# A change to a kernel

A Trainium2 kernel in Tile for eight cores. Each change is traced through the code before it is run; then its result is given, and at the end why.

## The inputs

From the reference program:

~~~python
D_MODEL = 2048
BATCH = 1
SEQ = 256
DEPTH = 1
ATTN_WIDTH = D_MODEL // 2
CONV_WIDTH = D_MODEL - ATTN_WIDTH
D_MIX = ATTN_WIDTH + CONV_WIDTH
DIFF_HEAD_DIM = 64
N_DIFF_HEADS = ATTN_WIDTH // (2 * DIFF_HEAD_DIM)
CONV_KERNEL = 31
Q_BLOCK = 128
PEER_HEADS = 8
PEER_KEYS = 128
N_EXPERTS = PEER_KEYS * PEER_KEYS
PEER_TOPK = 16
PEER_KEY_DIM = 256
PEER_TOK_BLOCK = 64
EPS = 1e-6
IN_COLS = 3 * ATTN_WIDTH + 2 * CONV_WIDTH
kernel_name = "hybrid_diffattn_conformer_peer_block"
_drawn_inputs = setup_float32
def setup_float32(seed: int = 0) -> dict:
    key = jax.random.key(0)
    ks = jax.random.split(key, 24)
    D = D_MODEL
    f32 = jnp.float32
    nrm = lambda k, shape, s: jax.random.normal(k, shape, f32) * s
    gain = lambda k, shape: 1.0 + nrm(k, shape, 0.05)
    return {
        "x": nrm(ks[0], (BATCH, SEQ, D), 1.0),
        "c": nrm(ks[1], (BATCH, D), 1.0),
        "w_ada": nrm(ks[2], (DEPTH, D, 6 * D), 0.2 * D ** -0.5),
        "b_ada": nrm(ks[3], (DEPTH, 6 * D), 0.01),
        "g_pre_mix": gain(ks[4], (DEPTH, D)),
        "g_post_mix": gain(ks[5], (DEPTH, D)),
        "g_pre_ffn": gain(ks[6], (DEPTH, D)),
        "g_post_ffn": gain(ks[7], (DEPTH, D)),
        "w_in": nrm(ks[8], (DEPTH, D, IN_COLS), D ** -0.5),
        "lambda_q1": nrm(ks[9], (DEPTH, DIFF_HEAD_DIM), 0.1),
        "lambda_k1": nrm(ks[10], (DEPTH, DIFF_HEAD_DIM), 0.1),
        "lambda_q2": nrm(ks[11], (DEPTH, DIFF_HEAD_DIM), 0.1),
        "lambda_k2": nrm(ks[12], (DEPTH, DIFF_HEAD_DIM), 0.1),
        "g_subln": gain(ks[13], (DEPTH, 2 * DIFF_HEAD_DIM)),
        "conv_w": nrm(ks[14], (DEPTH, CONV_KERNEL, CONV_WIDTH), CONV_KERNEL ** -0.5),
        "conv_b": nrm(ks[15], (DEPTH, CONV_WIDTH), 0.01),
        "conv_ln_g": gain(ks[16], (DEPTH, CONV_WIDTH)),
        "conv_ln_b": nrm(ks[17], (DEPTH, CONV_WIDTH), 0.01),
        "w_out": nrm(ks[18], (DEPTH, D_MIX, D), D_MIX ** -0.5),
        "peer_wq": nrm(ks[19], (DEPTH, D, PEER_HEADS * PEER_KEY_DIM), D ** -0.5),
        "peer_k1": nrm(ks[20], (DEPTH, PEER_KEYS, PEER_KEY_DIM // 2), (PEER_KEY_DIM // 2) ** -0.5),
        "peer_k2": nrm(ks[21], (DEPTH, PEER_KEYS, PEER_KEY_DIM // 2), (PEER_KEY_DIM // 2) ** -0.5),
        "peer_u": nrm(ks[22], (DEPTH, N_EXPERTS, D), D ** -0.5),
        "peer_v": nrm(ks[23], (DEPTH, N_EXPERTS, D), (PEER_HEADS * PEER_TOPK) ** -0.5),
    }
def setup_float32(seed=0):
    import zlib
    import numpy as np
    out = dict(_drawn_inputs(seed))
    spreads = {}
    factors = {'g_pre_mix': 3.672,
     'g_post_mix': 4.355,
     'g_post_ffn': 8.0,
     'lambda_q1': 8.0,
     'lambda_k1': 8.0,
     'lambda_k2': 31.777,
     'g_subln': 5.113,
     'conv_b': 8.0,
     'conv_ln_g': 5.733,
     'conv_ln_b': 8.0,
     'lambda_q2': 2.778}
    for name, (base, spread) in spreads.items():
        noise = np.random.default_rng([zlib.crc32(name.encode()), seed]).standard_normal(out[name].shape)
        drawn = base * np.exp(spread * noise) if base else spread * noise
        out[name] = __import__('jax').numpy.asarray(drawn.astype(out[name].dtype))
    for name, factor in factors.items():
        out[name] = (out[name] * factor).astype(out[name].dtype)
    return out
def setup_inputs():
    return {k: jnp.asarray(v).astype(jnp.bfloat16) for k, v in setup_float32(0).items()}
~~~

## The kernel

This version passes the check below. Parts that the changes do not touch are left out, as marked.

~~~python
import contextlib
import numpy as np
from concourse import bass, mybir
F32 = mybir.dt.float32
BF = mybir.dt.bfloat16
U32 = mybir.dt.uint32
ACT = mybir.ActivationFunctionType
ALU = mybir.AluOpType
AX = mybir.AxisListType
GROUPS = [list(range(8))]
EPS = 1e-6
LAMBDA_INIT = 0.8 - 0.6 * 1.0
NV = 9
NT = 20
U_EARLY, U_MID = 3, 12
CORES = ("core_a", "core_b", "hbm")
TT = range(2)
def input_shard_spec():
    last2 = (None, CORES)
    return {
        "w_ada": (None, CORES, None),
        "c": last2,
        "g_post_mix": last2,
        "g_pre_ffn": last2,
        "g_post_ffn": last2,
        "conv_w": (None, None, CORES),
        "conv_b": last2,
        "conv_ln_g": last2,
        "conv_ln_b": last2,
        "w_out": (None, None, CORES),
        "peer_wq": (None, None, CORES),
        "peer_u": (None, CORES, None),
        "peer_v": (None, CORES, None),
    }
class Exchange:
    def __init__(self, tc, outs):
        self.ctx = tc.collective(replica_groups=GROUPS, shared_outs=outs, sems=len(outs))
        self.cc = self.ctx.__enter__()
        self.n = 0
    def send(self, out, in_, pattern, form="repeat"):
        sem = self.cc.sems[self.n]
        self.n += 1
        inc = self.cc.remote_dma_broadcast_einops(out, in_, remote_sem=sem, **{form: pattern})
        self.cc.wait_inc(sem, inc, acquire=[out])
    def close(self):
        self.ctx.__exit__(None, None, None)
def kernel(tc, ins, outs):
# ... lines 48 to 50 left out
    bulk = []
    def pace(ins_, depth=2, after=None):
        if len(bulk) >= depth:
            tc.add_manual_dep(ins_.ins, bulk[-depth].ins.name, dep, reason="pace")
        if after is not None:
            tc.add_manual_dep(ins_.ins, after.ins.name, dep, reason="keep the queue clear for an exchange")
        bulk.append(ins_)
    def bulk_load(out, in_, depth=2, after=None):
        pace(sp.dma_start(out=out, in_=in_), depth, after)
    with contextlib.ExitStack() as st:
        K = st.enter_context(tc.sbuf_pool(name="keep", bufs=1))
        W = st.enter_context(tc.sbuf_pool(name="work", bufs=1))
        PS = st.enter_context(tc.psum_pool(name="ps", bufs=2))
        st.enter_context(tc.manual_schedule())
        def u4(shape, dt, name):
            return K.tile(list(shape), dt, name=name, tag="u4", bufs=16)
        def v4(shape, dt, name):
            return K.tile(list(shape), dt, name=name, tag="v4", bufs=NV)
        def o4(shape, dt, name):
            return K.tile(list(shape), dt, name=name, tag="o4", bufs=4)
        def w1(name, shape=(128, 256), dt=F32):
            return W.tile(list(shape), dt, name=name, tag="w1", bufs=10)
        def w2(name, shape=(128, 2, 256), dt=F32):
            return W.tile(list(shape), dt, name=name, tag="w2", bufs=5)
        def small(name, n=2, dt=F32):
            return K.tile([128, n], dt, name=name)
        def psum(tag, shape=(128, 512), dt=F32):
            return PS.tile(list(shape), dt, name=tag, bufs={"tr": 2, "mm": 4, "gg": 2}[tag])
        ident_f = K.tile([128, 128], F32, name="ident_f")
# ... lines 80 to 82 left out
        rowsA = K.tile([128, 128], BF, name="rowsA")
        rowsB = K.tile([128, 128], BF, name="rowsB")
        v.memset(rowsA[:], 0.0)
        v.memset(rowsB[:], 0.0)
        r128 = lambda ap: ap.rearrange("o (r q) -> (o r) q", q=128)
        ada_v = ins["w_ada"][0].rearrange("(k p) n -> p k n", p=128)
        def ada_load(i, start):
            pair = []
            for k in range(2):
                a = v4([128, 2048], BF, "ada")
                start(out=a[:], in_=ada_v[:, k, 2048 * i : 2048 * (i + 1)])
                pair.append(a)
            return pair
        adaA = [ada_load(i, sp.dma_start) for i in range(2)]
        s.dma_start(out=rowsA[48:50, :], in_=r128(ins["c"][:, :]))
        s.dma_start(out=rowsA[0:32, :], in_=r128(ins["b_ada"][:, 0:4096]))
        s.dma_start(out=rowsA[32:48, :], in_=r128(ins["g_pre_mix"][:, :]))
        x_nat = [u4([128, 2048], BF, "x_nat") for _ in TT]
        for tt in TT:
            sp.dma_start(out=x_nat[tt][:], in_=ins["x"][0, 128 * tt : 128 * tt + 128, :])
        pid = sp.partition_id()
# ... lines 104 to 111 left out
        ident_b = K.tile([128, 128], BF, name="ident_b")
        v.tensor_copy(ident_b[:], ident_f[:])
        ones_f = K.tile([128, 128], F32, name="ones_f")
        v.memset(ones_f[:], 1.0)
        brow = K.tile([1, 4], F32, name="brow")
        v.memset(brow[:], 0.0)
        upad = W.tile([128, 286], F32, name="upad")
        v.memset(upad[:, 0:30], 0.0)
        uhl = W.tile([128, 2, 288], BF, name="uhl")
        v.memset(uhl[:, :, 0:30], 0.0)
        def rsqrt(out, in_, scale, tmp):
            v.tensor_scalar(tmp, in_, scale, EPS, ALU.mult, ALU.add)
            s.activation(tmp, tmp, ACT.Sqrt)
            v.reciprocal(out, tmp)
        def rsqrt_newton(out, in_, scale, tmp):
            v.tensor_scalar(in_, in_, scale, EPS, ALU.mult, ALU.add)
            v.tensor_scalar(out.bitcast(U32), in_.bitcast(U32), 1, None, ALU.logical_shift_right)
            v.tensor_scalar(out.bitcast(U32), out.bitcast(U32), -1.0, float(0x5F3759DF), ALU.mult, ALU.add)
            for _ in range(3):
                v.tensor_tensor(tmp, out, out, ALU.mult)
                v.scalar_tensor_tensor(tmp, tmp, -0.5, in_, ALU.mult, ALU.mult)
                v.scalar_tensor_tensor(out, tmp, 1.5, out, ALU.add, ALU.mult)
        def bcast(cols, ps):
            for i, c_ in enumerate(cols):
                pe.matmul(ps[:, 128 * i : 128 * i + 128], c_.to_broadcast([128, 128]), ident_f[:], start=True, stop=True)
            return ps
        tp = psum("tr", (128, 128), BF)
        pe.transpose(tp[:], rowsA[:], ident_b[:])
        vecA = K.tile([128, 64], F32, name="vecA")
        v.tensor_copy(vecA[:], tp[:, 0:64])
        sig = small("sig")
        s.activation(sig[:], vecA[:, 48:50], ACT.Tanh, scale=0.5)
        v.tensor_scalar(sig[:], sig[:], 0.5, 0.5, ALU.mult, ALU.add)
        cs = small("cs")
        v.tensor_tensor(cs[:], sig[:], vecA[:, 48:50], ALU.mult)
        chl = K.tile([128, 2, 2], BF, name="chl")
        v.tensor_copy(chl[:, :, 0], cs[:])
        v.tensor_tensor(chl[:, :, 1], cs[:], chl[:, :, 0], ALU.subtract)
        def ada_mm(ps, cb0, a):
            for cb in range(16):
                for k in range(2):
                    pe.matmul(ps[:, cb0 + cb, :], a[k][:, 128 * cb : 128 * cb + 128], chl[:, k, :],
                              start=(k == 0), stop=(k == 1))
        mp1 = psum("mm", (128, 32, 2))
        ada_mm(mp1, 0, adaA[0])
        ada_mm(mp1, 16, adaA[1])
        m1p = small("m1p", 32)
        m1r = v.tensor_reduce(m1p[:], mp1[:], AX.X, ALU.add)
        m1g = K.tile([128, 8, 32], F32, name="m1g")
        ex = Exchange(tc, [m1g[:]])
        ex.send(m1g[:], m1p[:], "R p f -> S p R f")
        ex.close()
        win = {}
        win_v = ins["w_in"][0].rearrange("(k p) n -> p k n", p=128)
        for j in (4, 3, 0, 1, 2):
            win[j] = v4([128, 16, 128], BF, "win")
            bulk_load(win[j][:], win_v[:, :, bass.ds(pid * 128 + 1024 * j, 128)], after=m1r)
        g.dma_start(out=rowsB[39:41, :], in_=r128(ins["g_post_ffn"][:, :]))
        g.dma_start(
            out=rowsB[41:49, :],
# ... lines 172 to 174 left out
        lamv = K.tile([1, 4, 64], BF, name="lamv")
# ... lines 176 to 181 left out
        ssx = small("ssx")
        for tt in TT:
            junk = K.tile([128, 2048], BF, name="junk", tag="h2")
            s.activation(junk[:], x_nat[tt][:], ACT.Square, accum_out=ssx[:, tt : tt + 1])
        xT = [u4([128, 8, 256], BF, "xT") for _ in range(2)]
        def x_transpose(q):
            tp = psum("tr", (128, 4, 256), BF)
            for i in range(4):
                for tt in TT:
                    pe.transpose(tp[:, i, 128 * tt : 128 * tt + 128],
                                 x_nat[tt][:, 128 * (4 * q + i) : 128 * (4 * q + i + 1)], ident_b[:])
            v.tensor_copy(xT[q // 2][:, 4 * (q % 2) : 4 * (q % 2) + 4, :], tp[:])
        x_transpose(0)
        x_transpose(1)
# ... lines 196 to 198 left out
        gs = small("gs", 16)
        v.scalar_tensor_tensor(gs[:], mod1[:, 16:32], 1.0, vecA[:, 32:48], ALU.add, ALU.mult)
        hh = K.tile([128, 16, 2, 258], BF, name="hh", tag="b16")
        v.tensor_copy(hh[:, :, 0, 256], mod1[:, 0:16])
        v.tensor_tensor(hh[:, :, 0, 257], mod1[:, 0:16], hh[:, :, 0, 256], ALU.subtract)
        x_transpose(2)
        x_transpose(3)
        xd = lambda d: xT[d // 8][:, d % 8, :]
        for d in range(16):
            if d % 4 == 3:
                g.tensor_scalar(hh[:, d, 0, 0:256], xd(d), gs[:, d : d + 1], None, ALU.mult)
            else:
                s.activation(hh[:, d, 0, 0:256], xd(d), ACT.Copy, scale=gs[:, d : d + 1])
            v.scalar_tensor_tensor(hh[:, d, 1, 0:256], xd(d), gs[:, d : d + 1], hh[:, d, 0, 0:256], ALU.mult, ALU.subtract)
        rx, rtmp = small("rx"), small("rtmp")
        ssq = small("ssq")
        v.tensor_copy(ssq[:], ssx[:])
        rsqrt_newton(rx[:], ssq[:], 1.0 / 2048, rtmp[:])
        rel = K.tile([128, 384], F32, name="rel")
        ks = [slice(0, 128), slice(128, 384)]
        for tt in TT:
# ... lines 220 to 231 left out
        x_own = K.tile([128, 2, 256], BF, name="x_own")
# ... lines 233 to 236 left out
        k12 = K.tile([128, 2, 128], BF, name="k12")
        sp.dma_start(out=k12[:, 0, :], in_=ins["peer_k1"][0])
        sp.dma_start(out=k12[:, 1, :], in_=ins["peer_k2"][0])
        UT = {}
        uv = ins["peer_u"][0]
        def u_load(b):
            UT[b] = u4([128, 16, 128], BF, "ut")
            pace(sp.dma_start_transpose(out=UT[b][:], in_=uv[128 * b : 128 * b + 128, :]))
        for b in range(U_EARLY):
            u_load(b)
        def w256(name):
            out = []
            for i in range(2):
                w_ = v4([128, 8, 256], BF, name)
                bulk_load(w_[:], ins[name][0, 1024 * i : 1024 * i + 1024, :].rearrange("(k p) n -> p k n", p=128))
                out.append(w_)
            return out
        def proj_t(j):
            ps = psum("mm", (128, 258))
            for d in range(16):
                pe.matmul(ps[:], win[j][:, d, :], hh[:, d, 0, :], start=(d == 0), stop=False, skip_group_check=True)
                pe.matmul(ps[:, 0:256], win[j][:, d, :], hh[:, d, 1, 0:256], start=False, stop=(d == 15), skip_group_check=True)
            return ps
        def evac(ps, name):
            b_ = W.tile([128, 1], F32, name="pb", bufs=5)
            v.tensor_reduce(b_[:], ps[:, 256:258], AX.X, ALU.add)
            t_ = w1(name)
            v.tensor_tensor(t_[:], ps[:, 0:256], rb[:], ALU.mult)
            return t_, b_
        gate_ps = proj_t(4)
        rbp = bcast([rx[:, 0:1], rx[:, 1:2]], psum("gg", (128, 256)))
        rb = K.tile([128, 256], F32, name="rb")
        s.copy(rb[:], rbp[:])
        tp = psum("tr", (128, 128), BF)
        pe.transpose(tp[:], rowsB[:], ident_b[:])
        vec = K.tile([128, 64], F32, name="vec")
# ... lines 273 to 283 left out
        v.tensor_scalar(gt_[:], gt_[:], 0.5, 0.5, ALU.mult, ALU.add)
        a_ps = proj_t(3)
        at_, ab_ = evac(a_ps, "at_")
        v.scalar_tensor_tensor(upad[:, 30:286], at_[:], ab_[:], gt_[:], ALU.add, ALU.mult)
# ... lines 288 to 308 left out
        qT = qt_
        s.activation(qT[:], qt_[:], ACT.Identity, bias=qb_[:])
        k_ps = proj_t(1)
        yc = w2("yc")
        v.tensor_tensor(yc[:, 0, :], cps[:], last[0][:], ALU.add)
        s.activation(yc[:, 1, :], yc[:, 0, :], ACT.Square)
        ps = psum("gg", (128, 4))
        for tt in TT:
# ... lines 317 to 320 left out
        csg = K.tile([128, 8, 4], F32, name="csg")
# ... lines 322 to 325 left out
        m2g = K.tile([128, 8, 6], F32, name="m2g")
        xsg = K.tile([128, 8, 6], F32, name="xsg")
        h2 = K.tile([128, 2, 8, 2, 256], BF, name="h2", tag="h2")
        ex = Exchange(tc, [csg[:], yg[1, 0][:], yg[1, 1][:], m2g[:], yg[0, 0][:], yg[0, 1][:], xsg[:], h2[:, 0], h2[:, 1]])
        ex.send(csg[:], cst[:], "R p f -> S p R f")
        wout = w256("w_out")
        ada2 = [ada_load(i + 2, bulk_load) for i in range(2)]
        lp = K.tile([1, 2, 64], F32, name="lp")
        v.tensor_tensor(lp[:], lamv[:, 0:4:2, :], lamv[:, 1:4:2, :], ALU.mult)
        ls = K.tile([1, 2], F32, name="ls")
        v.tensor_reduce(ls[:], lp[:], AX.X, ALU.add)
        s.activation(ls[:], ls[:], ACT.Exp)
        v.tensor_scalar(brow[:, 0:1], ls[:, 0:1], ls[:, 1:2], LAMBDA_INIT, ALU.subtract, ALU.add)
        ps = psum("tr", (128, 4))
        pe.matmul(ps[:], ones_f[0:1, :], brow[:], start=True, stop=True)
        core = small("core", 4)
        v.tensor_copy(core[:], ps[:])
        neg_lam = small("neg_lam", 1)
        v.tensor_scalar(neg_lam[:], core[:, 0:1], -1.0, None, ALU.mult)
        gsub = small("gsub", 1)
        v.tensor_scalar(gsub[:], vec[:, 34:35], 1.0 - LAMBDA_INIT, None, ALU.mult)
        v.tensor_scalar(rel[:], rel[:], core[:, 1:2], None, ALU.mult)
        kt_, kb_ = evac(k_ps, "kt_")
        kT = kt_
        s.activation(kT[:], kt_[:], ACT.Identity, bias=kb_[:])
        sps = [psum("gg", (128, 384)), psum("mm", (128, 384))]
        v_ps = proj_t(2)
        for m in range(2):
            for tt in TT:
                pe.matmul(sps[m][:, ks[tt]], qT[64 * m : 64 * m + 64, 128 * tt : 128 * tt + 128],
                          kT[64 * m : 64 * m + 64, 0 : 128 * (tt + 1)], start=True, stop=True)
        sc = [w2("sc", (128, 384)) for _ in range(2)]
        mx, z_ = K.tile([128, 2, 2], F32, name="mx"), K.tile([128, 2, 2], F32, name="z_")
        for m in range(2):
            v.scalar_tensor_tensor(sc[m][:], sps[m][:], 0.125, rel[:], ALU.mult, ALU.add)
        for m in range(2):
            for tt in TT:
                v.tensor_reduce(mx[:, tt, m : m + 1], sc[m][:, ks[tt]], AX.X, ALU.max, negate=True)
        for m in range(2):
            for tt in TT:
                s.activation(sc[m][:, ks[tt]], sc[m][:, ks[tt]], ACT.Exp, bias=mx[:, tt, m : m + 1], accum_out=z_[:, tt, m : m + 1])
        vt_, vb_ = evac(v_ps, "vt_")
        s.activation(vt_[:], vt_[:], ACT.Identity, bias=vb_[:])
        ct = K.tile([128, 2, 2], F32, name="ct")
        v.tensor_reduce(ct[:].rearrange("p a b -> p (a b)"), csg[:].rearrange("p r f -> p f r"), AX.X, ALU.add)
        mean = small("mean")
        v.tensor_scalar(mean[:], ct[:, :, 0], 1.0 / 1024, None, ALU.mult)
        var = small("var")
        v.tensor_tensor(var[:], mean[:], mean[:], ALU.mult)
        v.scalar_tensor_tensor(var[:], ct[:, :, 1], 1.0 / 1024, var[:], ALU.mult, ALU.subtract)
        crs = small("crs")
        rsqrt_newton(crs[:], var[:], 1.0, rtmp[:])
        nmr = small("nmr")
        v.scalar_tensor_tensor(nmr[:], mean[:], -1.0, crs[:], ALU.mult, ALU.mult)
        b12 = psum("mm", (128, 2, 256))
        bcast([crs[:, 0:1], crs[:, 1:2]], b12[:, 0, :])
        bcast([nmr[:, 0:1], nmr[:, 1:2]], b12[:, 1, :])
        tp = psum("tr", (128, 2, 128))
        for tt in TT:
            pe.transpose(tp[:, tt, :], vt_[:, 128 * tt : 128 * tt + 128], ident_f[:])
        vv = w1("vv", (128, 2, 128))
        s.copy(vv[:], tp[:])
        yn = w1("yn")
        v.tensor_tensor(yn[:], yc[:, 0, :], b12[:, 0, :], ALU.mult)
        v.tensor_tensor(yn[:], yn[:], b12[:, 1, :], ALU.add)
# ... lines 391 to 395 left out
        yhl = {k: K.tile([128, 256], BF, name=f"yhl{k[0]}{k[1]}") for k in yg}
        def send_y(src, y):
            v.tensor_copy(yhl[src, 0][:], y)
            ex.send(yg[src, 0][:], yhl[src, 0][:], "R p t -> S p R t")
            v.tensor_tensor(yhl[src, 1][:], y, yhl[src, 0][:], ALU.subtract)
            ex.send(yg[src, 1][:], yhl[src, 1][:], "R p t -> S p R t")
        send_y(1, ys[:])
        dummy = K.tile([1, 1], F32, name="dummy")
# ... lines 404 to 406 left out
        for tt in TT:
            v.tensor_scalar(sc[0][:, ks[tt]], sc[0][:, ks[tt]], z_[:, tt, 0:1], None, ALU.mult)
        for tt in TT:
            v.scalar_tensor_tensor(sc[0][:, ks[tt]], sc[1][:, ks[tt]], z_[:, tt, 1:2], sc[0][:, ks[tt]], ALU.mult, ALU.add)
        tp = psum("tr", (128, 3, 128))
        for i in range(3):
            pe.transpose(tp[:, i, :], sc[0][:, 128 * i : 128 * i + 128], ident_f[:])
        aT = W.tile([128, 3, 128], F32, name="aT")
# ... lines 415 to 418 left out
        for tt in TT:
            for kb in range(tt + 1):
                pe.matmul(op[:, tt, :], aT[:, tt + kb, :], vv[:, kb, :], start=(kb == 0), stop=(kb == tt))
        ada_mm(mp2, 16, ada2[1])
        ada2.append(ada_load(4, bulk_load))
        wq = w256("peer_wq")
        so, ro, to = small("so"), small("ro"), small("to")
        jo = w1("jo", (128, 2, 128))
        for tt in TT:
            s.activation(jo[:, tt, :], op[:, tt, :], ACT.Square, accum_out=so[:, tt : tt + 1])
        rsqrt(ro[:], so[:], 1.0 / 128, to[:])
        on = w1("on", (128, 2, 128))
        tp = psum("tr", (128, 2, 128))
        for tt in TT:
# ... lines 433 to 436 left out
        def m2_cols(out, ps, q):
            v.tensor_reduce(out, ps[:, 16 * q : 16 * q + 16, :].rearrange("p (s j) h -> p s j h", j=2), AX.X, ALU.add)
        send_y(0, ya[:])
        ada_mm(mp2, 32, ada2[2])
        m2p = K.tile([128, 8, 6], F32, name="m2p")
        for q in range(3):
            m2_cols(m2p[:, :, 2 * q : 2 * q + 2], mp2, q)
        ex.n, n_m2 = 3, ex.n
        ex.send(m2g[:], m2p[:], "R p S f -> S p R f", "rearrange")
        ex.n = 6
        tp = psum("tr", (128, 2, 128), BF)
        pe.transpose(tp[:, 0, :], k12[:, 0, :], ident_b[:])
        pe.transpose(tp[:, 1, :], k12[:, 1, :], ident_b[:])
        keyT = K.tile([128, 2, 128], F32, name="keyT")
        s.copy(keyT[:], tp[:])
        mo = K.tile([128, 3, 2], F32, name="mo")
# ... lines 453 to 456 left out
        gs2 = small("gs2")
        v.scalar_tensor_tensor(gs2[:], mo[:, 2, :], 1.0, vec[:, 37:39], ALU.add, ALU.mult)
        mx_ps = [psum("mm", (128, 256)) for _ in TT]
        def out_mm(src, hl, tt):
            for r in range(8):
                pe.matmul(mx_ps[tt][:], yg[src, hl][:, r, 128 * tt : 128 * tt + 128], wout[src][:, r, :],
                          start=(src == 1 and r + hl == 0), stop=(src == 0 and r + hl == 8))
        for hl in range(2):
# ... lines 465 to 467 left out
        cmb = K.tile([128, 256], F32, name="cmb")
        s.copy(cmb[:], cmp_[:])
        for tt in TT:
            out_mm(0, 0, tt)
        for tt in TT:
            out_mm(0, 1, tt)
        mt = w2("mt")
        xst = K.tile([128, 2, 3], F32, name="xst")
        for tt in TT:
# ... lines 477 to 482 left out
        xs = K.tile([128, 2, 3], F32, name="xs")
        v.tensor_reduce(xs[:].rearrange("p a b -> p (a b)"), xsg[:].rearrange("p r f -> p f r"), AX.X, ALU.add)
        rm, t1, r1 = small("rm"), small("t1"), small("r1")
        rsqrt(rm[:], xs[:, :, 0], 1.0 / 2048, rtmp[:])
        v.tensor_tensor(t1[:], rm[:], xs[:, :, 2], ALU.mult)
        v.scalar_tensor_tensor(t1[:], xs[:, :, 1], 2.0, t1[:], ALU.mult, ALU.add)
        v.tensor_tensor(t1[:], t1[:], rm[:], ALU.mult)
        v.tensor_tensor(t1[:], t1[:], ssx[:], ALU.add)
        rsqrt(r1[:], t1[:], 1.0 / 2048, rtmp[:])
        x1, h2n = w2("x1"), w2("h2n")
        tp = psum("gg", (128, 2, 256))
        for tt in TT:
            v.scalar_tensor_tensor(x1[:, tt, :], mt[:, tt, :], rm[:, tt : tt + 1], x_own[:, tt, :], ALU.mult, ALU.add)
        for tt in TT:
            v.tensor_scalar(h2n[:, tt, :], x1[:, tt, :], r1[:, tt : tt + 1], None, ALU.mult)
            for j in range(2):
                pe.transpose(tp[:, j, 128 * tt : 128 * tt + 128], h2n[:, tt, 128 * j : 128 * j + 128], ident_f[:])
        h2o = [K.tile([128, 2, 256], BF, name=f"h2o{hl}") for hl in range(2)]
        h32 = w2("h32")
        for j in range(2):
            s.activation(h2o[0][:, j, :], tp[:, j, :], ACT.Identity, scale=gs2[:, j : j + 1], bias=mo[:, 1, j : j + 1])
            v.tensor_scalar(h32[:, j, :], tp[:, j, :], gs2[:, j : j + 1], mo[:, 1, j : j + 1], ALU.mult, ALU.add)
# ... lines 505 to 509 left out
        x1n = K.tile([128, 2, 256], BF, name="x1n")
        s.copy(x1n[:], x1[:])
        for b in range(U_EARLY, U_MID):
            u_load(b)
        qp = [psum("mm", (128, 256)) for _ in range(2)]
        for hl in range(2):
# ... lines 516 to 522 left out
        ga = K.tile([128, 2, 16, 256], BF, name="ga", tag="b16")
        ge, act = ga[:, 0], ga[:, 1]
        def u_matmul(b):
            ps = psum("mm", (128, 256))
            for d in range(16):
                pe.matmul(ps[:], UT[b][:, d, :], h2[:, 0, d // 2, d % 2, :], start=(d == 0), stop=(d == 15))
            s.activation(ge[:, b, :], ps[:], ACT.Gelu)
        def top16(jobs):
            for vals, idx, src, tmp in jobs:
                v.max(vals[:, 0:8], src)
            for vals, idx, src, tmp in jobs:
                v.match_replace(tmp, vals[:, 0:8], src, -1e30)
            for vals, idx, src, tmp in jobs:
                v.max(vals[:, 8:16], tmp)
            for vals, idx, src, tmp in jobs:
                v.max_index(idx[:, 0:8], vals[:, 0:8], src)
            for vals, idx, src, tmp in jobs:
                v.max_index(idx[:, 8:16], vals[:, 8:16], tmp)
        tv = K.tile([128, 2, 3, 16], F32, name="tv")
        ti = K.tile([128, 2, 3, 16], U32, name="ti")
        jobs = []
        for tt in TT:
# ... lines 545 to 554 left out
        for tt in TT:
# ... lines 556 to 559 left out
        et = K.tile([128, 2, 16], F32, name="et")
        en = K.tile([128, 2, 16], F32, name="en")
# ... lines 562 to 564 left out
        pi = K.tile([128, 2, 2, 16], U32, name="pi")
        pf = K.tile([128, 2, 2, 16], F32, name="pf")
        tf = K.tile([128, 2, 2, 16], F32, name="tf")
# ... lines 568 to 572 left out
        for tt in TT:
# ... lines 574 to 576 left out
        rt = K.tile([128, 2, 3, 16], BF, name="rt")
        for tt in TT:
# ... lines 579 to 588 left out
        rta = K.tile([128, 8, 2, 3, 16], BF, name="rta")
        ex = Exchange(tc, [rta[:]])
# ... lines 591 to 600 left out
        rtb = K.tile([128, 2, 3, 8, 16], BF, name="rtb")
        for tt in TT:
            v.tensor_copy(rtb[:, tt], rta[:, :, tt].rearrange("p h f k -> p f h k"))
        slp = psum("gg", (128, 2, 3, 16))
        for tt in TT:
            for f in range(3):
                pe.matmul(slp[:, tt, f, :], rtb[:, tt, f].rearrange("p h k -> p (h k)"), sel[:], start=True, stop=True)
        sl = K.tile([128, 2, 3, 16], BF, name="sl")
        v.tensor_copy(sl[:], slp[:])
        gr = [K.tile([128, 8, 16, 16], BF, name=f"gr{tt}") for tt in TT]
        ex = Exchange(tc, [t_[:] for t_ in gr])
        for tt in TT:
# ... lines 613 to 634 left out
        V = {}
        vvw = ins["peer_v"][0].rearrange("(b p) d -> p b d", p=128)
        for b in range(16):
            V[b] = (v4 if b < NV else u4)([128, 2048], BF, "V")
            bulk_load(V[b][:], vvw[:, b, :])
# ... lines 640 to 643 left out
        m3p = K.tile([128, 8, 2], F32, name="m3p")
# ... lines 645 to 648 left out
        m3g = K.tile([128, 8, 2], F32, name="m3g")
        x1a = [u4([128, 8, 256], BF, "x1a") for _ in TT]
        ffr = [u4([128, 8, 256], BF, "ffr") for _ in TT]
        fia2 = K.tile([128, 2, 8, 129], F32, name="fia2", tag="h2")
        ex = Exchange(tc, [m3g[:], x1a[0][:], x1a[1][:], ffr[0][:], fia2[:, 0], ffr[1][:], fia2[:, 1]])
        ex.send(m3g[:], m3p[:], "R p S f -> S p R f", "rearrange")
        for tt in TT:
            ex.send(x1a[tt][:], x1n[:, tt, :], "R p d -> S p R d")
        def gate_act(tt, b0, n):
            bs, ts = slice(b0, b0 + n), slice(128 * tt, 128 * tt + 128)
            v.tensor_tensor(act[:, bs, ts].rearrange("p b (r t) -> p b r t", r=8),
                            ge[:, bs, ts].rearrange("p b (r t) -> p b r t", r=8),
                            gr[tt][:, :, bs, :].rearrange("p r b t -> p b r t"), ALU.mult)
        ffp = [u4([128, 8, 256], BF, "ffp") for _ in TT]
        def v_out(tt, dc, ps):
            for i, copy in enumerate((s.copy, v.tensor_copy)):
                copy(ffp[tt][:, 2 * dc + i, :], ps[:, 256 * i : 256 * i + 256])
        def v_mm(tt, dc, b, ps):
            pe.matmul(ps[:], act[:, b, 128 * tt : 128 * tt + 128], V[b][:, 512 * dc : 512 * dc + 512], start=(b == 0), stop=(b == 15))
        for tt in TT:
# ... lines 669 to 682 left out
        def v_dc(tt, dc, tag):
            ps = psum(tag, (128, 512))
            for b in range(16):
                v_mm(tt, dc, b, ps)
            v_out(tt, dc, ps)
        def reduce_ff(tt):
            fp = psum("tr", (128, 256))
            for r in range(8):
                pe.matmul(fp[:], ident_b[:], ffr[tt][:, r, :], start=(r == 0), stop=(r == 7))
            fin = K.tile([128, 129], F32, name=f"fin{tt}")
            jf = w1("jf")
            s.activation(jf[:], fp[:], ACT.Square, accum_out=fin[:, 128:129])
            v.tensor_tensor(fin[:, 0:128].bitcast(BF), fp[:], cfb[:], ALU.mult)
            ex.send(fia2[:, tt], fin[:], "R p f -> S p R f")
        def finish(tt):
            fia = fia2[:, tt]
            sf, rf = small(f"sf{tt}", 1), small(f"rf{tt}", 1)
            v.tensor_reduce(sf[:], fia[:, :, 128:129].rearrange("p r o -> p (r o)"), AX.X, ALU.add)
            rsqrt(rf[:], sf[:], 1.0 / 2048, rtmp[:, tt : tt + 1])
            oo = u4([128, 8, 256], BF, "oo")
            for h in range(2):
                hs = slice(4 * h, 4 * h + 4)
                v.scalar_tensor_tensor(oo[:, hs], fia[:, hs, 0:128].bitcast(BF), rf[:], x1a[tt][:, hs], ALU.mult, ALU.add)
                sp.dma_start(out=outs[0][0, 128 * tt : 128 * tt + 128, 1024 * h : 1024 * h + 1024],
                             in_=oo[:, hs].rearrange("p a b -> p (a b)"))
        v_dc(1, 0, "gg")
        cfp = bcast([cf[:, 0:1], cf[:, 1:2]], psum("tr", (128, 256)))
        cfb = K.tile([128, 256], F32, name="cfb")
# ... lines 711 to 721 left out
~~~

## The check

Each version is built for the chip and then run in the instruction-level simulator with its race detector on. The run must end, and the outputs must be finite and agree with the reference within bounds. A version can fail by a data race, a semaphore race, a deadlock, NaN or inf, wrong values, a read of memory that it has not written, or a refusal by the build. The simulator fills memory that was never written with NaN and refuses most reads of bytes that still belong to an earlier tile. Tile gives a tile its slot at its first write; tiles of one tag take their slots in the order in which the code first writes them, while other ready work may be reordered; a deadlock over slots is found when the kernel is built. The race detector takes semaphore waits and drains, with what follows from them, as order. Queue order serves between TensorE's matmuls and transposes, except in the row-tile case below; on another engine it does not order a compute instruction's write after an earlier compute instruction's read, whatever the distance. It also counts as data races, when nothing orders them, two engines on one PSUM bank and 32-partition quadrant, reads included; two matmuls from different row tiles of one tiling mode into one bank and quadrant; and two Pool instructions in which different Q7 cores both read or both write the same 16 partitions, the cores being counted from each operand's start partition. A wait on an engine's compute instruction covers its earlier compute instructions. Most reads of SBUF or PSUM bytes last written under another tensor's name are refused, padding included.

## Change 1, to the kernel above

~~~diff
--- before.py
+++ after.py
@@ -10,9 +10,9 @@
 GROUPS = [list(range(8))]
 EPS = 1e-6
 LAMBDA_INIT = 0.8 - 0.6 * 1.0
-NV = 9
 NT = 20
-U_EARLY, U_MID = 3, 12
+U_MID = 9
+V_EARLY = 8
 CORES = ("core_a", "core_b", "hbm")
 TT = range(2)
 def input_shard_spec():
@@ -65,7 +65,7 @@
         def u4(shape, dt, name):
             return K.tile(list(shape), dt, name=name, tag="u4", bufs=16)
         def v4(shape, dt, name):
-            return K.tile(list(shape), dt, name=name, tag="v4", bufs=NV)
+            return K.tile(list(shape), dt, name=name, tag="v4", bufs=9)
         def o4(shape, dt, name):
             return K.tile(list(shape), dt, name=name, tag="o4", bufs=4)
         def w1(name, shape=(128, 256), dt=F32):
@@ -80,6 +80,10 @@
         g.memset(ident_f[:], 0.0)
         g.affine_select(out=ident_f[:], in_=ident_f[:], pattern=[[-1, 128]], compare_op=ALU.not_equal,
                         fill=1.0, base=0, channel_multiplier=1)
+        m1g = K.tile([128, 8, 32], F32, name="m1g")
+        ex = Exchange(tc, [m1g[:]])
+        rowsC = K.tile([2, 128], BF, name="rowsC")
+        s.dma_start(out=rowsC[:], in_=ins["c"].rearrange("o (r q) -> (o r) q", q=128))
         rowsA = K.tile([128, 128], BF, name="rowsA")
         rowsB = K.tile([128, 128], BF, name="rowsB")
         v.memset(rowsA[:], 0.0)
@@ -94,7 +98,6 @@
                 pair.append(a)
             return pair
         adaA = [ada_load(i, sp.dma_start) for i in range(2)]
-        s.dma_start(out=rowsA[48:50, :], in_=r128(ins["c"][:, :]))
         s.dma_start(out=rowsA[0:32, :], in_=r128(ins["b_ada"][:, 0:4096]))
         s.dma_start(out=rowsA[32:48, :], in_=r128(ins["g_pre_mix"][:, :]))
         x_nat = [u4([128, 2048], BF, "x_nat") for _ in TT]
@@ -124,26 +127,26 @@
             s.activation(tmp, tmp, ACT.Sqrt)
             v.reciprocal(out, tmp)
         def rsqrt_newton(out, in_, scale, tmp):
-            v.tensor_scalar(in_, in_, scale, EPS, ALU.mult, ALU.add)
-            v.tensor_scalar(out.bitcast(U32), in_.bitcast(U32), 1, None, ALU.logical_shift_right)
-            v.tensor_scalar(out.bitcast(U32), out.bitcast(U32), -1.0, float(0x5F3759DF), ALU.mult, ALU.add)
+            yield v.tensor_scalar(in_, in_, scale, EPS, ALU.mult, ALU.add)
+            yield v.tensor_scalar(out.bitcast(U32), in_.bitcast(U32), 1, None, ALU.logical_shift_right)
+            yield v.tensor_scalar(out.bitcast(U32), out.bitcast(U32), -1.0, float(0x5F3759DF), ALU.mult, ALU.add)
             for _ in range(3):
-                v.tensor_tensor(tmp, out, out, ALU.mult)
-                v.scalar_tensor_tensor(tmp, tmp, -0.5, in_, ALU.mult, ALU.mult)
-                v.scalar_tensor_tensor(out, tmp, 1.5, out, ALU.add, ALU.mult)
+                yield v.tensor_tensor(tmp, out, out, ALU.mult)
+                yield v.scalar_tensor_tensor(tmp, tmp, -0.5, in_, ALU.mult, ALU.mult)
+                yield v.scalar_tensor_tensor(out, tmp, 1.5, out, ALU.add, ALU.mult)
         def bcast(cols, ps):
             for i, c_ in enumerate(cols):
                 pe.matmul(ps[:, 128 * i : 128 * i + 128], c_.to_broadcast([128, 128]), ident_f[:], start=True, stop=True)
             return ps
-        tp = psum("tr", (128, 128), BF)
-        pe.transpose(tp[:], rowsA[:], ident_b[:])
-        vecA = K.tile([128, 64], F32, name="vecA")
-        v.tensor_copy(vecA[:], tp[:, 0:64])
+        tp = psum("tr", (128, 2), BF)
+        pe.transpose(tp[:], rowsC[:], ident_b[0:2, 0:2])
+        cT = small("cT")
+        v.tensor_copy(cT[:], tp[:])
         sig = small("sig")
-        s.activation(sig[:], vecA[:, 48:50], ACT.Tanh, scale=0.5)
+        s.activation(sig[:], cT[:], ACT.Tanh, scale=0.5)
         v.tensor_scalar(sig[:], sig[:], 0.5, 0.5, ALU.mult, ALU.add)
         cs = small("cs")
-        v.tensor_tensor(cs[:], sig[:], vecA[:, 48:50], ALU.mult)
+        v.tensor_tensor(cs[:], sig[:], cT[:], ALU.mult)
         chl = K.tile([128, 2, 2], BF, name="chl")
         v.tensor_copy(chl[:, :, 0], cs[:])
         v.tensor_tensor(chl[:, :, 1], cs[:], chl[:, :, 0], ALU.subtract)
@@ -154,18 +157,21 @@
                               start=(k == 0), stop=(k == 1))
         mp1 = psum("mm", (128, 32, 2))
         ada_mm(mp1, 0, adaA[0])
+        tp = psum("tr", (128, 128), BF)
+        pe.transpose(tp[:], rowsA[:], ident_b[:])
+        vecA = K.tile([128, 64], F32, name="vecA")
+        v.tensor_copy(vecA[:], tp[:, 0:64])
         ada_mm(mp1, 16, adaA[1])
         m1p = small("m1p", 32)
         m1r = v.tensor_reduce(m1p[:], mp1[:], AX.X, ALU.add)
-        m1g = K.tile([128, 8, 32], F32, name="m1g")
-        ex = Exchange(tc, [m1g[:]])
         ex.send(m1g[:], m1p[:], "R p f -> S p R f")
         ex.close()
         win = {}
         win_v = ins["w_in"][0].rearrange("(k p) n -> p k n", p=128)
         for j in (4, 3, 0, 1, 2):
             win[j] = v4([128, 16, 128], BF, "win")
-            bulk_load(win[j][:], win_v[:, :, bass.ds(pid * 128 + 1024 * j, 128)], after=m1r)
+            for k in range(0, 16, 8):
+                bulk_load(win[j][:, k : k + 8], win_v[:, k : k + 8, bass.ds(pid * 128 + 1024 * j, 128)], after=m1r if bulk else None)
         g.dma_start(out=rowsB[39:41, :], in_=r128(ins["g_post_ffn"][:, :]))
         g.dma_start(
             out=rowsB[41:49, :],
@@ -184,36 +190,37 @@
             junk = K.tile([128, 2048], BF, name="junk", tag="h2")
             s.activation(junk[:], x_nat[tt][:], ACT.Square, accum_out=ssx[:, tt : tt + 1])
         xT = [u4([128, 8, 256], BF, "xT") for _ in range(2)]
-        def x_transpose(q):
+        def x_transpose(q, copy):
             tp = psum("tr", (128, 4, 256), BF)
             for i in range(4):
                 for tt in TT:
                     pe.transpose(tp[:, i, 128 * tt : 128 * tt + 128],
                                  x_nat[tt][:, 128 * (4 * q + i) : 128 * (4 * q + i + 1)], ident_b[:])
-            v.tensor_copy(xT[q // 2][:, 4 * (q % 2) : 4 * (q % 2) + 4, :], tp[:])
-        x_transpose(0)
-        x_transpose(1)
+            copy(xT[q // 2][:, 4 * (q % 2) : 4 * (q % 2) + 4, :], tp[:])
+        x_transpose(0, v.tensor_copy)
         mod1 = small("mod1", 32)
         v.tensor_reduce(mod1[:], m1g[:].rearrange("p r f -> p f r"), AX.X, ALU.add)
         v.tensor_tensor(mod1[:], mod1[:], vecA[:, 0:32], ALU.add)
         gs = small("gs", 16)
         v.scalar_tensor_tensor(gs[:], mod1[:, 16:32], 1.0, vecA[:, 32:48], ALU.add, ALU.mult)
+        x_transpose(1, v.tensor_copy)
         hh = K.tile([128, 16, 2, 258], BF, name="hh", tag="b16")
         v.tensor_copy(hh[:, :, 0, 256], mod1[:, 0:16])
         v.tensor_tensor(hh[:, :, 0, 257], mod1[:, 0:16], hh[:, :, 0, 256], ALU.subtract)
-        x_transpose(2)
-        x_transpose(3)
+        x_transpose(2, s.copy)
+        x_transpose(3, v.tensor_copy)
         xd = lambda d: xT[d // 8][:, d % 8, :]
+        rx, rtmp = small("rx"), small("rtmp")
+        ssq = small("ssq")
+        v.tensor_copy(ssq[:], ssx[:])
+        newton = rsqrt_newton(rx[:], ssq[:], 1.0 / 2048, rtmp[:])
         for d in range(16):
+            next(newton, None)
             if d % 4 == 3:
                 g.tensor_scalar(hh[:, d, 0, 0:256], xd(d), gs[:, d : d + 1], None, ALU.mult)
             else:
                 s.activation(hh[:, d, 0, 0:256], xd(d), ACT.Copy, scale=gs[:, d : d + 1])
             v.scalar_tensor_tensor(hh[:, d, 1, 0:256], xd(d), gs[:, d : d + 1], hh[:, d, 0, 0:256], ALU.mult, ALU.subtract)
-        rx, rtmp = small("rx"), small("rtmp")
-        ssq = small("ssq")
-        v.tensor_copy(ssq[:], ssx[:])
-        rsqrt_newton(rx[:], ssq[:], 1.0 / 2048, rtmp[:])
         rel = K.tile([128, 384], F32, name="rel")
         ks = [slice(0, 128), slice(128, 384)]
         for tt in TT:
@@ -237,13 +244,14 @@
         k12 = K.tile([128, 2, 128], BF, name="k12")
         sp.dma_start(out=k12[:, 0, :], in_=ins["peer_k1"][0])
         sp.dma_start(out=k12[:, 1, :], in_=ins["peer_k2"][0])
-        UT = {}
-        uv = ins["peer_u"][0]
+        UT, V = {}, {}
+        uv, vvw = ins["peer_u"][0], ins["peer_v"][0]
         def u_load(b):
             UT[b] = u4([128, 16, 128], BF, "ut")
             pace(sp.dma_start_transpose(out=UT[b][:], in_=uv[128 * b : 128 * b + 128, :]))
-        for b in range(U_EARLY):
-            u_load(b)
+        def v_load(b, **kw):
+            V[b] = (u4 if (5 <= b < 11 or b == 15) else v4)([128, 2048], BF, "V")
+            bulk_load(V[b][:], vvw[128 * b : 128 * b + 128, :], **kw)
         def w256(name):
             out = []
             for i in range(2):
@@ -251,9 +259,11 @@
                 bulk_load(w_[:], ins[name][0, 1024 * i : 1024 * i + 1024, :].rearrange("(k p) n -> p k n", p=128))
                 out.append(w_)
             return out
-        def proj_t(j):
-            ps = psum("mm", (128, 258))
-            for d in range(16):
+        wout = w256("w_out")
+        ada2 = [ada_load(2, bulk_load)]
+        def proj_t(j, ps=None, ds=range(16)):
+            ps = ps or psum("mm", (128, 258))
+            for d in ds:
                 pe.matmul(ps[:], win[j][:, d, :], hh[:, d, 0, :], start=(d == 0), stop=False, skip_group_check=True)
                 pe.matmul(ps[:, 0:256], win[j][:, d, :], hh[:, d, 1, 0:256], start=False, stop=(d == 15), skip_group_check=True)
             return ps
@@ -283,6 +293,21 @@
                 v.tensor_scalar(dg[j // 16][:, j % 16, :], ident_b[:], vec[:, j : j + 1], None, ALU.mult)
         v.tensor_scalar(gt_[:], gt_[:], 0.5, 0.5, ALU.mult, ALU.add)
         a_ps = proj_t(3)
+        lp = K.tile([1, 2, 64], F32, name="lp")
+        v.tensor_tensor(lp[:], lamv[:, 0:4:2, :], lamv[:, 1:4:2, :], ALU.mult)
+        ls = K.tile([1, 2], F32, name="ls")
+        v.tensor_reduce(ls[:], lp[:], AX.X, ALU.add)
+        s.activation(ls[:], ls[:], ACT.Exp)
+        v.tensor_scalar(brow[:, 0:1], ls[:, 0:1], ls[:, 1:2], LAMBDA_INIT, ALU.subtract, ALU.add)
+        ps = psum("tr", (128, 4))
+        pe.matmul(ps[:], ones_f[0:1, :], brow[:], start=True, stop=True)
+        core = small("core", 4)
+        v.tensor_copy(core[:], ps[:])
+        neg_lam = small("neg_lam", 1)
+        v.tensor_scalar(neg_lam[:], core[:, 0:1], -1.0, None, ALU.mult)
+        gsub = small("gsub", 1)
+        v.tensor_scalar(gsub[:], vec[:, 34:35], 1.0 - LAMBDA_INIT, None, ALU.mult)
+        v.tensor_scalar(rel[:], rel[:], core[:, 1:2], None, ALU.mult)
         at_, ab_ = evac(a_ps, "at_")
         v.scalar_tensor_tensor(upad[:, 30:286], at_[:], ab_[:], gt_[:], ALU.add, ALU.mult)
         v.tensor_copy(uhl[:, 0, 30:286], upad[:, 30:286])
@@ -308,7 +333,7 @@
         qt_, qb_ = evac(q_ps, "qt_")
         qT = qt_
         s.activation(qT[:], qt_[:], ACT.Identity, bias=qb_[:])
-        k_ps = proj_t(1)
+        k_ps = proj_t(1, ds=range(7))
         yc = w2("yc")
         v.tensor_tensor(yc[:, 0, :], cps[:], last[0][:], ALU.add)
         s.activation(yc[:, 1, :], yc[:, 0, :], ACT.Square)
@@ -318,6 +343,7 @@
                 pe.matmul(ps[:, 2 * tt + i : 2 * tt + i + 1], yc[:, i, 128 * tt : 128 * tt + 128], ones_f[:, 0:1], start=True, stop=True)
         cst = small("cst", 4)
         v.tensor_copy(cst[:], ps[:])
+        proj_t(1, k_ps, range(7, 16))
         csg = K.tile([128, 8, 4], F32, name="csg")
         yg = {}
         for src in (1, 0):
@@ -328,66 +354,53 @@
         h2 = K.tile([128, 2, 8, 2, 256], BF, name="h2", tag="h2")
         ex = Exchange(tc, [csg[:], yg[1, 0][:], yg[1, 1][:], m2g[:], yg[0, 0][:], yg[0, 1][:], xsg[:], h2[:, 0], h2[:, 1]])
         ex.send(csg[:], cst[:], "R p f -> S p R f")
-        wout = w256("w_out")
-        ada2 = [ada_load(i + 2, bulk_load) for i in range(2)]
-        lp = K.tile([1, 2, 64], F32, name="lp")
-        v.tensor_tensor(lp[:], lamv[:, 0:4:2, :], lamv[:, 1:4:2, :], ALU.mult)
-        ls = K.tile([1, 2], F32, name="ls")
-        v.tensor_reduce(ls[:], lp[:], AX.X, ALU.add)
-        s.activation(ls[:], ls[:], ACT.Exp)
-        v.tensor_scalar(brow[:, 0:1], ls[:, 0:1], ls[:, 1:2], LAMBDA_INIT, ALU.subtract, ALU.add)
-        ps = psum("tr", (128, 4))
-        pe.matmul(ps[:], ones_f[0:1, :], brow[:], start=True, stop=True)
-        core = small("core", 4)
-        v.tensor_copy(core[:], ps[:])
-        neg_lam = small("neg_lam", 1)
-        v.tensor_scalar(neg_lam[:], core[:, 0:1], -1.0, None, ALU.mult)
-        gsub = small("gsub", 1)
-        v.tensor_scalar(gsub[:], vec[:, 34:35], 1.0 - LAMBDA_INIT, None, ALU.mult)
-        v.tensor_scalar(rel[:], rel[:], core[:, 1:2], None, ALU.mult)
         kt_, kb_ = evac(k_ps, "kt_")
         kT = kt_
         s.activation(kT[:], kt_[:], ACT.Identity, bias=kb_[:])
         sps = [psum("gg", (128, 384)), psum("mm", (128, 384))]
-        v_ps = proj_t(2)
+        v_ps = proj_t(2, ds=range(5))
         for m in range(2):
             for tt in TT:
                 pe.matmul(sps[m][:, ks[tt]], qT[64 * m : 64 * m + 64, 128 * tt : 128 * tt + 128],
                           kT[64 * m : 64 * m + 64, 0 : 128 * (tt + 1)], start=True, stop=True)
-        sc = [w2("sc", (128, 384)) for _ in range(2)]
-        mx, z_ = K.tile([128, 2, 2], F32, name="mx"), K.tile([128, 2, 2], F32, name="z_")
-        for m in range(2):
-            v.scalar_tensor_tensor(sc[m][:], sps[m][:], 0.125, rel[:], ALU.mult, ALU.add)
-        for m in range(2):
-            for tt in TT:
-                v.tensor_reduce(mx[:, tt, m : m + 1], sc[m][:, ks[tt]], AX.X, ALU.max, negate=True)
-        for m in range(2):
-            for tt in TT:
-                s.activation(sc[m][:, ks[tt]], sc[m][:, ks[tt]], ACT.Exp, bias=mx[:, tt, m : m + 1], accum_out=z_[:, tt, m : m + 1])
-        vt_, vb_ = evac(v_ps, "vt_")
-        s.activation(vt_[:], vt_[:], ACT.Identity, bias=vb_[:])
+        proj_t(2, v_ps, range(5, 16))
         ct = K.tile([128, 2, 2], F32, name="ct")
-        v.tensor_reduce(ct[:].rearrange("p a b -> p (a b)"), csg[:].rearrange("p r f -> p f r"), AX.X, ALU.add)
+        cr = v.tensor_reduce(ct[:].rearrange("p a b -> p (a b)"), csg[:].rearrange("p r f -> p f r"), AX.X, ALU.add)
         mean = small("mean")
         v.tensor_scalar(mean[:], ct[:, :, 0], 1.0 / 1024, None, ALU.mult)
         var = small("var")
         v.tensor_tensor(var[:], mean[:], mean[:], ALU.mult)
         v.scalar_tensor_tensor(var[:], ct[:, :, 1], 1.0 / 1024, var[:], ALU.mult, ALU.subtract)
         crs = small("crs")
-        rsqrt_newton(crs[:], var[:], 1.0, rtmp[:])
+        newton = rsqrt_newton(crs[:], var[:], 1.0, rtmp[:])
+        sc = [w2("sc", (128, 384)) for _ in range(2)]
+        mx, z_ = K.tile([128, 2, 2], F32, name="mx"), K.tile([128, 2, 2], F32, name="z_")
+        for m in range(2):
+            next(newton)
+            v.scalar_tensor_tensor(sc[m][:], sps[m][:], 0.125, rel[:], ALU.mult, ALU.add)
+        for m in range(2):
+            for tt in TT:
+                next(newton)
+                v.tensor_reduce(mx[:, tt, m : m + 1], sc[m][:, ks[tt]], AX.X, ALU.max, negate=True)
+        for _ in newton:
+            pass
+        for m in range(2):
+            for tt in TT:
+                s.activation(sc[m][:, ks[tt]], sc[m][:, ks[tt]], ACT.Exp, bias=mx[:, tt, m : m + 1], accum_out=z_[:, tt, m : m + 1])
         nmr = small("nmr")
         v.scalar_tensor_tensor(nmr[:], mean[:], -1.0, crs[:], ALU.mult, ALU.mult)
         b12 = psum("mm", (128, 2, 256))
         bcast([crs[:, 0:1], crs[:, 1:2]], b12[:, 0, :])
         bcast([nmr[:, 0:1], nmr[:, 1:2]], b12[:, 1, :])
+        yn = w1("yn")
+        v.tensor_tensor(yn[:], yc[:, 0, :], b12[:, 0, :], ALU.mult)
+        vt_, vb_ = evac(v_ps, "vt_")
+        v.tensor_tensor(yn[:], yn[:], b12[:, 1, :], ALU.add)
+        s.activation(vt_[:], vt_[:], ACT.Identity, bias=vb_[:])
         tp = psum("tr", (128, 2, 128))
         for tt in TT:
             pe.transpose(tp[:, tt, :], vt_[:, 128 * tt : 128 * tt + 128], ident_f[:])
         vv = w1("vv", (128, 2, 128))
-        s.copy(vv[:], tp[:])
-        yn = w1("yn")
-        v.tensor_tensor(yn[:], yc[:, 0, :], b12[:, 0, :], ALU.mult)
-        v.tensor_tensor(yn[:], yn[:], b12[:, 1, :], ALU.add)
         v.tensor_scalar(yn[:], yn[:], vec[:, 32:33], vec[:, 33:34], ALU.mult, ALU.add)
         ys = w1("ys")
         s.activation(ys[:], yn[:], ACT.Tanh, scale=0.5)
@@ -400,6 +413,7 @@
             v.tensor_tensor(yhl[src, 1][:], y, yhl[src, 0][:], ALU.subtract)
             ex.send(yg[src, 1][:], yhl[src, 1][:], "R p t -> S p R t")
         send_y(1, ys[:])
+        s.copy(vv[:], tp[:])
         dummy = K.tile([1, 1], F32, name="dummy")
         s.activation(dummy[:], ones_f[0:1, 0:1], ACT.Sqrt)
         v.reciprocal(z_[:].rearrange("p a b -> p (a b)"), z_[:].rearrange("p a b -> p (a b)"))
@@ -419,9 +433,11 @@
         for tt in TT:
             for kb in range(tt + 1):
                 pe.matmul(op[:, tt, :], aT[:, tt + kb, :], vv[:, kb, :], start=(kb == 0), stop=(kb == tt))
+        ada2 += [ada_load(i, bulk_load) for i in (3, 4)]
+        wq = w256("peer_wq")
         ada_mm(mp2, 16, ada2[1])
-        ada2.append(ada_load(4, bulk_load))
-        wq = w256("peer_wq")
+        for b in range(V_EARLY):
+            v_load(b)
         so, ro, to = small("so"), small("ro"), small("to")
         jo = w1("jo", (128, 2, 128))
         for tt in TT:
@@ -468,9 +484,8 @@
         cmb = K.tile([128, 256], F32, name="cmb")
         s.copy(cmb[:], cmp_[:])
         for tt in TT:
-            out_mm(0, 0, tt)
-        for tt in TT:
-            out_mm(0, 1, tt)
+            for hl in range(2):
+                out_mm(0, hl, tt)
         mt = w2("mt")
         xst = K.tile([128, 2, 3], F32, name="xst")
         for tt in TT:
@@ -484,24 +499,27 @@
         v.tensor_reduce(xs[:].rearrange("p a b -> p (a b)"), xsg[:].rearrange("p r f -> p f r"), AX.X, ALU.add)
         rm, t1, r1 = small("rm"), small("t1"), small("r1")
         rsqrt(rm[:], xs[:, :, 0], 1.0 / 2048, rtmp[:])
+        x1, h2n = w2("x1"), w2("h2n")
         v.tensor_tensor(t1[:], rm[:], xs[:, :, 2], ALU.mult)
+        v.scalar_tensor_tensor(x1[:, 0, :], mt[:, 0, :], rm[:, 0:1], x_own[:, 0, :], ALU.mult, ALU.add)
         v.scalar_tensor_tensor(t1[:], xs[:, :, 1], 2.0, t1[:], ALU.mult, ALU.add)
         v.tensor_tensor(t1[:], t1[:], rm[:], ALU.mult)
         v.tensor_tensor(t1[:], t1[:], ssx[:], ALU.add)
-        rsqrt(r1[:], t1[:], 1.0 / 2048, rtmp[:])
-        x1, h2n = w2("x1"), w2("h2n")
-        tp = psum("gg", (128, 2, 256))
-        for tt in TT:
-            v.scalar_tensor_tensor(x1[:, tt, :], mt[:, tt, :], rm[:, tt : tt + 1], x_own[:, tt, :], ALU.mult, ALU.add)
+        v.tensor_scalar(rtmp[:], t1[:], 1.0 / 2048, EPS, ALU.mult, ALU.add)
+        s.activation(rtmp[:], rtmp[:], ACT.Sqrt)
+        v.scalar_tensor_tensor(x1[:, 1, :], mt[:, 1, :], rm[:, 1:2], x_own[:, 1, :], ALU.mult, ALU.add)
+        v.reciprocal(r1[:], rtmp[:])
+        hps = [psum("gg", (128, 256)) for _ in range(2)]
         for tt in TT:
             v.tensor_scalar(h2n[:, tt, :], x1[:, tt, :], r1[:, tt : tt + 1], None, ALU.mult)
             for j in range(2):
-                pe.transpose(tp[:, j, 128 * tt : 128 * tt + 128], h2n[:, tt, 128 * j : 128 * j + 128], ident_f[:])
+                pe.transpose(hps[j][:, 128 * tt : 128 * tt + 128], h2n[:, tt, 128 * j : 128 * j + 128], ident_f[:])
         h2o = [K.tile([128, 2, 256], BF, name=f"h2o{hl}") for hl in range(2)]
         h32 = w2("h32")
         for j in range(2):
-            s.activation(h2o[0][:, j, :], tp[:, j, :], ACT.Identity, scale=gs2[:, j : j + 1], bias=mo[:, 1, j : j + 1])
-            v.tensor_scalar(h32[:, j, :], tp[:, j, :], gs2[:, j : j + 1], mo[:, 1, j : j + 1], ALU.mult, ALU.add)
+            s.activation(h2o[0][:, j, :], hps[j][:], ACT.Identity, scale=gs2[:, j : j + 1], bias=mo[:, 1, j : j + 1])
+        for j in (1, 0):
+            v.tensor_scalar(h32[:, j, :], hps[j][:], gs2[:, j : j + 1], mo[:, 1, j : j + 1], ALU.mult, ALU.add)
         ex.send(h2[:, 0], h2o[0][:], "R p j t -> S p R j t")
         v.tensor_tensor(h2o[1][:], h32[:], h2o[0][:], ALU.subtract)
         ex.send(h2[:, 1], h2o[1][:], "R p j t -> S p R j t")
@@ -509,7 +527,7 @@
         s.activation(dummy[:], ones_f[0:1, 0:1], ACT.Gelu)
         x1n = K.tile([128, 2, 256], BF, name="x1n")
         s.copy(x1n[:], x1[:])
-        for b in range(U_EARLY, U_MID):
+        for b in range(U_MID):
             u_load(b)
         qp = [psum("mm", (128, 256)) for _ in range(2)]
         for hl in range(2):
@@ -632,11 +650,8 @@
                     "R p S f -> S p R f", "rearrange")
         ex.close()
         ada3 = ada_load(5, bulk_load)
-        V = {}
-        vvw = ins["peer_v"][0].rearrange("(b p) d -> p b d", p=128)
-        for b in range(16):
-            V[b] = (v4 if b < NV else u4)([128, 2048], BF, "V")
-            bulk_load(V[b][:], vvw[:, b, :])
+        for b in range(V_EARLY, 16):
+            v_load(b)
         for b in range(11, 14):
             u_matmul(b)
         mp3 = psum("gg", (128, 16, 2))
@@ -702,7 +717,13 @@
             oo = u4([128, 8, 256], BF, "oo")
             for h in range(2):
                 hs = slice(4 * h, 4 * h + 4)
-                v.scalar_tensor_tensor(oo[:, hs], fia[:, hs, 0:128].bitcast(BF), rf[:], x1a[tt][:, hs], ALU.mult, ALU.add)
+                f = fia[:, hs, 0:128].bitcast(BF)
+                if h == 0:
+                    v.scalar_tensor_tensor(oo[:, hs], f, rf[:], x1a[tt][:, hs], ALU.mult, ALU.add)
+                    fs = w2("fs", (128, 4, 256), BF)
+                    s.activation(fs[:], fia[:, 4:8, 0:128].bitcast(BF), ACT.Copy, scale=rf[:])
+                else:
+                    v.tensor_tensor(oo[:, hs], fs[:], x1a[tt][:, hs], ALU.add)
                 sp.dma_start(out=outs[0][0, 128 * tt : 128 * tt + 128, 1024 * h : 1024 * h + 1024],
                              in_=oo[:, hs].rearrange("p a b -> p (a b)"))
         v_dc(1, 0, "gg")
~~~

### Trace

1. Hunks in order.
 - Constants: `NV`, `U_EARLY` go; `U_MID = 9`, `V_EARLY = 8`; tag v4 keeps 9 slots.
 - `m1g` and its Exchange open early; new `rowsC` [2,128].
 - `rowsA[48:50]` load removed.
 - `rsqrt_newton` becomes a generator.
 - `cT` replaces `vecA[:, 48:50]`; the `vecA` transpose moves between the two `ada_mm` calls (tag tr).
 - `win` loads in halves; the first has no `after`.
 - `x_transpose` takes a copy engine; the first Newton runs inside the `hh` loop.
 - Early `u_load` removed; `v_load` with a u4/v4 split; `wout` and one `ada_load` earlier.
 - `proj_t` splits by `ds`; lambda block moves up.
 - `ct` and the second Newton interleave with the softmax; `yn` before `vt_`; `vv` copy after `send_y(1)`.
 - `ada2` 3 and 4, `wq`, then V0..7.
 - `out_mm` loop order; `x1`, `hps` (two gg banks), `h32` order.
 - V8..15 late; `fs` (tag w2) in `finish`.

2. Exchange opened early. Is another open at once? `ex.close()` still precedes the Exchange with `csg`, so no nesting. It has one semaphore and one `send`, so `cc.sems[0]` is used once. `m1g` is its own single-buffer tile.

3. `rowsC`. `c` is sharded to 256 columns, so `"o (r q) -> (o r) q"` gives [2,128]. The DMA fills all that the transpose reads. The transpose has K=2, identity `ident_b[0:2, 0:2]`, output [128,2] bf16: dtype unchanged, and two slots fill one aligned 4-byte word, as the Trainium skill's PSUM page wants for a 2-byte transpose. `ident_b` is written before. `vecA[:, 48:50]` is now zero from the memset, and no printed line reads it. `vecA` is written before `mod1` reads it.

4. Generators. There are 3 + 3·3 = 12 yields. First use: the `hh` loop calls `next(newton, None)` 16 times; d=0 gives the scale step, d=11 the last yield, d=12 ends it. `rx` is complete before `bcast([rx...])`. Second use: 2 + 4 = 6 `next` calls, then `for _ in newton` runs the other 6 before `nmr` reads `crs`. Every printed caller is consumed. `rtmp` goes to `rsqrt` only afterwards. The DVE chain needs semaphores despite program order; Tile writes them.

5. `win` halves. k=0 and k=8, eight blocks each, cover all 16. `after=m1r if bulk else None` is evaluated before `pace` appends, so only the first half is free; its v4 slot is the fifth and unused. Data complete.

6. `x_transpose(2, s.copy)`: ScalarE may read bf16 from PSUM and writes bf16 to SBUF. Each tr tile has its own bank. Fine.

7. `proj_t` splits. `k_ps`: d=0..6 with start at d=0, then the `yc` sums go to a gg bank, then d=7..15 with stop at d=15. The second call passes `k_ps`, so no new bank. `first_mm` clears only its own bank, so the partial sum in the mm bank survives. `v_ps` splits at 5 likewise, with score matmuls between. Those use row tiles 0 and 64, but m=0 and m=1 write `sps[0]` and `sps[1]`, two banks. Do `evac` reads follow the second halves? `evac(k_ps)` and `evac(v_ps)` are after them.

8. Moved lambda block. It reads `lamv`, `brow`, `vec`, `rel`; the lines that finish filling them are partly left out, but those blocks stand above the new place. `core` is printed before `rel` is scaled, and `rel` is read only later, at `sc`.

9. `ct` before `sc`: VectorE now waits for `csg` before freeing `sps`. Does the exchange need anything behind that wait? Its source `cst` is copied earlier and the send is issued before. No cycle. `b12` takes an mm bank while `v_ps` still lives; `sps[1]` has been read by `sc`, so two of four printed tiles stay live. The home of `mp2` is left out; one more bank would still fit.

10. `vv` copy later. `tp` must not be rebound first; `send_y` does not bind it, and of the lines between, two are left out. The tr bank is held until `s.copy(vv[:], tp[:])`, before the next printed tr tile.

11. v4 slots, 9. adaA 4 + win 5 fill it. `wout` 2 and `ada2[0]` 2 reuse adaA, read by `ada_mm(mp1...)`. `ada2[1]`, `ada2[2]`, `wq` are 6 tiles; win gives 5 and `ada2[0]` 2, its matmul being in left-out lines. Live: wout 2, ada2[1] 2, ada2[2] 2, wq 2, one free. V0 takes it; V1, V2 take `ada2[1]` after `ada_mm(mp2, 16, ...)`. V3 and V4 need `ada2[2]`, read by `ada_mm(mp2, 32, ada2[2])` further down.
 Is that a slot deadlock? That matmul needs `ada2[2]`, whose load is ahead of V3 on the sp queue, plus TensorE work depending on ScalarE and VectorE. None of it needs a v4 tile written after V3. The wait resolves.

12. Late v4: `ada3` 2 and V11..14 with V0..4 resident. `wout` and `wq` are done, 4 free: `ada3` and V11, V12. V13, V14 need `ada3` read by the later `ada_mm` on `mp3` (left out). The UTs for `u_matmul(11..13)` should be loaded ahead, in left-out lines; nothing printed makes that matmul wait for V13. V15 (u4) follows, then `x1a`, also after it. Resident V in v4: 0..4 and 11..14 = 9, exactly full.

13. u4, 16 slots. Among the first writes are x_nat 2, xT 2, V5..7 3, UT0..8 9. UT9..12 take slots that are free by then; UT13..15 wait on matmuls of UT0..2. Where these late `u_load` calls stand is left out. End: V 5..10 and 15 = 7, x1a 2, ffr 2, ffp 2, oo 2 = 15. Fits. V8..10 come after ten or so UTs are consumed.
 Transposes near remote DMAs: the Trainium skill warns of a hang when they are in flight together; Tile serialises transposes against remote-DMA sends, and the change removes early transposes.

14. `out_mm`: per tt, hl 0 then 1; stop falls on `r + hl == 8`, hl=1 r=7, the last. Separate banks per tt.

15. `x1`, `hps`. `rm` is ready before `x1[:, 0, :]`; `rtmp` is rewritten after `rsqrt(rm...)`. `x1[:, 1, :]` precedes `h2n[:, 1]`. gg has two slots and `cmp_` has been copied to `cmb`. ScalarE reads `hps[0]`, `hps[1]` and VectorE `hps[1]`, `hps[0]`: same-bank pairs of engines, which Tile's bank tracker orders.

16. `fs`: 4·256 bf16 = 2048 bytes, equal to the w2 slot of 2·256 fp32. `fia[:, 4:8, 0:128].bitcast(BF)` is [128,4,256], matching. It is written at h=0, read at h=1. One extra bf16 rounding of the FFN term is about the size of the output's own rounding.
 New SBUF is `rowsC` and `cT`, a few hundred bytes.

17. Weighing. The riskiest accesses are V3/V4 and V13/V14, whose slots are freed by matmuls later in the code. They close on `ada_mm(mp2, 32, ada2[2])` needing only loads ahead of V3, and on nothing printed making the `ada_mm` on `mp3` wait for V13. What remains open is the left-out placing of the `u_load` calls from 9 on. No printed line yields a fault; the forecast is a pass.

Verdict before the run: it passes the check (chance of passing: 73 in 100).

### Result

The version passed the check.

## Why change 1 passed

A near version deadlocked:

~~~text
concourse.bass_interp.DeadlockException: Deadlock detected!
Tile V_1578 (needed by I-1579, InstDMACopy from kernel.py::59) is waiting for a slot of tag 'v4' of pool 'keep' (bufs=9); all of that tag's slots are held by V_1570, V_1572, V_1574, V_1576, V_879, V_881, V_883, V_885, V_887.
If the tiles on a line above must be live at the same time, raise bufs= for their tag or give some of them another tag.
Core 0, ins I-1794, InstMatmult from kernel.py::682 deadlocked waiting for instruction I-1579, InstDMACopy from kernel.py::59 to complete in instruction I-1794
[cut]
~~~

From that version to this one:

~~~diff
--- before.py
+++ after.py
@@ -251,5 +251,5 @@
             pace(sp.dma_start_transpose(out=UT[b][:], in_=uv[128 * b : 128 * b + 128, :]))
         def v_load(b, **kw):
-            V[b] = (u4 if 5 <= b < 11 else v4)([128, 2048], BF, "V")
+            V[b] = (u4 if (5 <= b < 11 or b == 15) else v4)([128, 2048], BF, "V")
             bulk_load(V[b][:], vvw[128 * b : 128 * b + 128, :], **kw)
         def w256(name):
~~~

The tightest place is tag v4, `bufs=9`. Every block of V is kept for the output matmuls: `v_mm` reads `V[b]` for all 16 values of b, and a later group, as `v_dc` shows, goes through all 16 again after an earlier one has read V15. A v4 slot held by V is therefore not released before V15 has been read.

By the rule in `v_load`, V0 to V4 and V11 to V14 take v4: 5 + 4 = 9, exactly all slots. `b == 15` sends the last block to u4, whose slots come free as the UT blocks are consumed.

The near version lacks that clause, so V15 is a tenth v4 tile. Its message shows this: `V_1578`, needed by the DMA `I-1579`, waits while the slots are held by five tiles numbered `V_879` to `V_887` (likely V0 to V4) and four numbered `V_1570` to `V_1576` (likely V11 to V14). The matmul `I-1794`, likely one with b = 15, waits for that load. The load waits for a slot that only finished matmuls would free.

The deciding rule is in the code, the settings of the tag and the check: a slot is taken at first write and kept while the tile is still to be read. In u4 the late tiles are seven V plus x1a, ffr, ffp and oo at two each, 15 of 16.

The trace in hindsight. Step 12 decided it: it lists V0 to V4 with V11 to V14 as "exactly full" and places V15 in u4. Step 13 adds the u4 side: 7 + 8 = 15 of 16. Step 17 names V3/V4 and V13/V14 as the riskiest; the near run shows the break one tile later, at V15.

The result settles for this version the slot waits that steps 11 and 12 argued partly from left-out lines: the release of `ada2[0]`, and of `ada3` by the matmul on `mp3`. It also settles step 13's open point, the placing of the later `u_load` calls, and step 8's unseen fills of `lamv`, `brow`, `vec` and `rel`. Step 13's warning about transposes near remote DMAs is not answered for the chip by a simulator pass.

To carry over. When resident tiles are divided between two tags, count those that must be live together in each tag against its `bufs`, down to the last block, since one tile too many in a tag deadlocks when all are held until a matmul that needs the last.
